# Folding the attention sink into the windowed branch's probability rows, with matching changes to the row tiles and the normaliser

A Trainium2 kernel in Tile, reviewed for correctness before it was run.

## The reference

~~~python
import jax
import jax.numpy as jnp
from jax import lax
import numpy as np
D_MODEL = 1024
BATCH = 1
SEQ = 1024
DEPTH = 1
GRID_W = 64
CTX_LEN = 256
HEAD_DIM = 64
A_HEADS = 8
A_KV_HEADS = 2
A_GROUPS = A_HEADS // A_KV_HEADS
B_HEADS = 8
B_KV_HEADS = 2
B_GROUPS = B_HEADS // B_KV_HEADS
WINDOW = 128
BLOCK = 128
ROPE_THETA = 10000.0
D_FF = 2816
CONV_WIDTH = 3
LN_EPS = 1e-5
QK_EPS = 1e-6
N_MOD = 6
DEEPNORM_ALPHA = (2.0 * DEPTH) ** 0.25
DEEPNORM_BETA = (8.0 * DEPTH) ** -0.25
OFF_QA = 0
OFF_KA = OFF_QA + A_HEADS * HEAD_DIM
OFF_VA = OFF_KA + A_KV_HEADS * HEAD_DIM
OFF_QB = OFF_VA + A_KV_HEADS * HEAD_DIM
OFF_KB = OFF_QB + B_HEADS * HEAD_DIM
OFF_VB = OFF_KB + B_KV_HEADS * HEAD_DIM
OFF_GA = OFF_VB + B_KV_HEADS * HEAD_DIM
OFF_GB = OFF_GA + D_MODEL
IN_COLS = OFF_GB + D_MODEL
kernel_name = "hybrid_window_axial_gqa_convffn_dit_layer"
def _layer_norm(x, g, b):
    xf = x.astype(jnp.float32)
    mu = jnp.mean(xf, axis=-1, keepdims=True)
    var = jnp.mean(jnp.square(xf - mu), axis=-1, keepdims=True)
    return ((xf - mu) * lax.rsqrt(var + LN_EPS) * g + b).astype(x.dtype)
def _qk_rms(t, g):
    tf = t.astype(jnp.float32)
    return (tf * lax.rsqrt(jnp.mean(tf * tf, axis=-1, keepdims=True) + QK_EPS) * g).astype(t.dtype)
def _axial_rope_tables(n_tok, dtype):
    pos = jnp.arange(n_tok, dtype=jnp.int32)
    rows = (pos // GRID_W).astype(jnp.float32)
    cols = (pos % GRID_W).astype(jnp.float32)
    n_freq = HEAD_DIM // 4
    inv_freq = ROPE_THETA ** (-jnp.arange(n_freq, dtype=jnp.float32) / n_freq)
    ang_r = rows[:, None, None] * inv_freq
    ang_c = cols[:, None, None] * inv_freq
    return (jnp.cos(ang_r).astype(dtype), jnp.sin(ang_r).astype(dtype),
            jnp.cos(ang_c).astype(dtype), jnp.sin(ang_c).astype(dtype))
def _rotate_half(t, cos, sin):
    t1, t2 = jnp.split(t, 2, axis=-1)
    return jnp.concatenate([t1 * cos - t2 * sin, t2 * cos + t1 * sin], axis=-1)
def _rope_2d(t, tables):
    cos_r, sin_r, cos_c, sin_c = tables
    t_row, t_col = jnp.split(t, 2, axis=-1)
    return jnp.concatenate([_rotate_half(t_row, cos_r, sin_r), _rotate_half(t_col, cos_c, sin_c)], axis=-1)
def _gqa_scores(q, k):
    return jnp.einsum("bqhgd,bkhd->bhgqk", q, k).astype(jnp.float32) * (HEAD_DIM ** -0.5)
def _gqa_values(p, v):
    return jnp.einsum("bhgqk,bkhd->bqhgd", p.astype(v.dtype), v)
def _sink_softmax(scores, sink):
    sink = sink.astype(jnp.float32)[:, :, None, None]
    m = jnp.maximum(jnp.max(scores, axis=-1, keepdims=True), sink)
    e = jnp.exp(scores - m)
    return e / (jnp.sum(e, axis=-1, keepdims=True) + jnp.exp(sink - m))
def _windowed_attention(q, k, v, k_ctx, v_ctx, sink):
    bsz, n_tok = q.shape[:2]
    pad = ((0, 0), (BLOCK, BLOCK), (0, 0), (0, 0))
    k_pad = jnp.pad(k, pad)
    v_pad = jnp.pad(v, pad)
    ctx_mask = jnp.ones((BLOCK, k_ctx.shape[1]), dtype=bool)
    def one_block(i):
        start = i * BLOCK
        q_blk = lax.dynamic_slice_in_dim(q, start, BLOCK, axis=1)
        k_blk = jnp.concatenate([lax.dynamic_slice_in_dim(k_pad, start, 3 * BLOCK, axis=1), k_ctx], axis=1)
        v_blk = jnp.concatenate([lax.dynamic_slice_in_dim(v_pad, start, 3 * BLOCK, axis=1), v_ctx], axis=1)
        q_pos = start + jnp.arange(BLOCK)
        k_pos = start - BLOCK + jnp.arange(3 * BLOCK)
        band = ((jnp.abs(q_pos[:, None] - k_pos[None, :]) <= WINDOW)
                & (k_pos[None, :] >= 0) & (k_pos[None, :] < n_tok))
        mask = jnp.concatenate([band, ctx_mask], axis=1)
        scores = jnp.where(mask, _gqa_scores(q_blk, k_blk), -jnp.inf)
        return _gqa_values(_sink_softmax(scores, sink), v_blk)
    out = lax.map(one_block, jnp.arange(n_tok // BLOCK))
    return jnp.moveaxis(out, 0, 1).reshape(bsz, n_tok, -1)
def _global_attention(q, k_all, v_all):
    bsz, n_tok = q.shape[:2]
    def one_block(i):
        q_blk = lax.dynamic_slice_in_dim(q, i * BLOCK, BLOCK, axis=1)
        p = jax.nn.softmax(_gqa_scores(q_blk, k_all), axis=-1)
        return _gqa_values(p, v_all)
    out = lax.map(one_block, jnp.arange(n_tok // BLOCK))
    return jnp.moveaxis(out, 0, 1).reshape(bsz, n_tok, -1)
def _merge_branches(o_a, o_b, gate_logits, w_branch_a, w_branch_b, w_out):
    g_a, g_b = jnp.split(jax.nn.sigmoid(gate_logits), 2, axis=-1)
    return (g_a * (o_a @ w_branch_a) + g_b * (o_b @ w_branch_b)) @ w_out
def _context_kv(h_c, w_in, b_in, k_norm_g):
    bsz, n_ctx, _ = h_c.shape
    kv_a = (h_c @ w_in[:, OFF_KA:OFF_QB] + b_in[OFF_KA:OFF_QB]).reshape(bsz, n_ctx, 2 * A_KV_HEADS, HEAD_DIM)
    kv_b = (h_c @ w_in[:, OFF_KB:OFF_GA] + b_in[OFF_KB:OFF_GA]).reshape(bsz, n_ctx, 2 * B_KV_HEADS, HEAD_DIM)
    k_a, v_a = jnp.split(kv_a, 2, axis=2)
    k_b, v_b = jnp.split(kv_b, 2, axis=2)
    return (k_a, v_a, _qk_rms(k_b, k_norm_g), v_b)
def _latent_token_mixer(h, kv_ctx, w_in, b_in, sink, q_norm_g, k_norm_g,
                        w_branch_a, w_branch_b, w_out, rope):
    bsz, n_tok, _ = h.shape
    k_a_c, v_a_c, k_b_c, v_b_c = kv_ctx
    proj = h @ w_in + b_in
    def heads(lo, hi, n):
        return proj[..., lo:hi].reshape(bsz, n_tok, n, HEAD_DIM)
    q_a = _rope_2d(heads(OFF_QA, OFF_KA, A_HEADS), rope).reshape(bsz, n_tok, A_KV_HEADS, A_GROUPS, HEAD_DIM)
    k_a = _rope_2d(heads(OFF_KA, OFF_VA, A_KV_HEADS), rope)
    v_a = heads(OFF_VA, OFF_QB, A_KV_HEADS)
    q_b = _rope_2d(_qk_rms(heads(OFF_QB, OFF_KB, B_HEADS), q_norm_g), rope).reshape(
        bsz, n_tok, B_KV_HEADS, B_GROUPS, HEAD_DIM)
    k_b = _rope_2d(_qk_rms(heads(OFF_KB, OFF_VB, B_KV_HEADS), k_norm_g), rope)
    v_b = heads(OFF_VB, OFF_GA, B_KV_HEADS)
    o_a = _windowed_attention(q_a, k_a, v_a, k_a_c, v_a_c, sink.reshape(A_KV_HEADS, A_GROUPS))
    o_b = _global_attention(q_b, jnp.concatenate([k_b, k_b_c], axis=1), jnp.concatenate([v_b, v_b_c], axis=1))
    return _merge_branches(o_a, o_b, proj[..., OFF_GA:], w_branch_a, w_branch_b, w_out)
def _context_token_mixer(h_c, kv_ctx, w_in, b_in, sink, q_norm_g, w_branch_a, w_branch_b, w_out):
    bsz, n_ctx, _ = h_c.shape
    k_a_c, v_a_c, k_b_c, v_b_c = kv_ctx
    q_a = (h_c @ w_in[:, OFF_QA:OFF_KA] + b_in[OFF_QA:OFF_KA]).reshape(bsz, n_ctx, A_KV_HEADS, A_GROUPS, HEAD_DIM)
    q_b = _qk_rms((h_c @ w_in[:, OFF_QB:OFF_KB] + b_in[OFF_QB:OFF_KB]).reshape(bsz, n_ctx, B_HEADS, HEAD_DIM),
                  q_norm_g).reshape(bsz, n_ctx, B_KV_HEADS, B_GROUPS, HEAD_DIM)
    gate_logits = h_c @ w_in[:, OFF_GA:] + b_in[OFF_GA:]
    o_a = _gqa_values(_sink_softmax(_gqa_scores(q_a, k_a_c), sink.reshape(A_KV_HEADS, A_GROUPS)), v_a_c)
    o_b = _gqa_values(jax.nn.softmax(_gqa_scores(q_b, k_b_c), axis=-1), v_b_c)
    return _merge_branches(o_a.reshape(bsz, n_ctx, -1), o_b.reshape(bsz, n_ctx, -1), gate_logits,
                           w_branch_a, w_branch_b, w_out)
def _conv_ffn(h, w_up, conv_w, conv_b, w_down):
    u = h @ w_up
    half = CONV_WIDTH // 2
    u = lax.conv_general_dilated(u, conv_w[:, None, :], window_strides=(1,), padding=((half, half),),
                                 dimension_numbers=("NWC", "WIO", "NWC"),
                                 feature_group_count=u.shape[-1]) + conv_b
    gate, val = jnp.split(u, 2, axis=-1)
    return (jax.nn.silu(gate) * val) @ w_down
def setup_inputs(seed: int = 0) -> dict:
    key = jax.random.key(seed)
    ks = jax.random.split(key, 24)
    f32 = jnp.float32
    def normal(k, shape, scale):
        return jax.random.normal(k, shape, f32) * scale
    L = DEPTH
    return {
        "x": normal(ks[0], (BATCH, SEQ, D_MODEL), 1.0),
        "c": normal(ks[1], (BATCH, D_MODEL), 1.0),
        "ctx": normal(ks[2], (BATCH, CTX_LEN, D_MODEL), 1.0),
        "c_ctx": normal(ks[3], (D_MODEL,), 1.0),
        "w_mod": normal(ks[4], (L, D_MODEL, N_MOD * D_MODEL), 0.5 * D_MODEL ** -0.5),
        "b_mod": normal(ks[5], (L, N_MOD * D_MODEL), 0.02),
        "w_in": normal(ks[6], (L, D_MODEL, IN_COLS), D_MODEL ** -0.5),
        "b_in": normal(ks[7], (L, IN_COLS), 0.02),
        "attn_sink": normal(ks[8], (L, A_HEADS), 0.5),
        "q_norm_g": 1.0 + normal(ks[9], (L, HEAD_DIM), 0.05),
        "k_norm_g": 1.0 + normal(ks[10], (L, HEAD_DIM), 0.05),
        "w_branch_a": normal(ks[11], (L, A_HEADS * HEAD_DIM, D_MODEL), (A_HEADS * HEAD_DIM) ** -0.5),
        "w_branch_b": normal(ks[12], (L, B_HEADS * HEAD_DIM, D_MODEL), (B_HEADS * HEAD_DIM) ** -0.5),
        "w_out": normal(ks[13], (L, D_MODEL, D_MODEL), DEEPNORM_BETA * D_MODEL ** -0.5),
        "ln1_g": 1.0 + normal(ks[14], (L, D_MODEL), 0.05),
        "ln1_b": normal(ks[15], (L, D_MODEL), 0.02),
        "w_up": normal(ks[16], (L, D_MODEL, 2 * D_FF), D_MODEL ** -0.5),
        "conv_w": normal(ks[17], (L, CONV_WIDTH, 2 * D_FF), CONV_WIDTH ** -0.5),
        "conv_b": normal(ks[18], (L, 2 * D_FF), 0.02),
        "w_down": normal(ks[19], (L, D_FF, D_MODEL), DEEPNORM_BETA * D_FF ** -0.5),
        "ln2_g": 1.0 + normal(ks[20], (L, D_MODEL), 0.05),
        "ln2_b": normal(ks[21], (L, D_MODEL), 0.02),
    }
def reference(x, c, ctx, c_ctx, w_mod, b_mod, w_in, b_in, attn_sink, q_norm_g, k_norm_g,
              w_branch_a, w_branch_b, w_out, ln1_g, ln1_b, w_up, conv_w, conv_b, w_down,
              ln2_g, ln2_b):
    n_tok = x.shape[1]
    rope = _axial_rope_tables(n_tok, x.dtype)
    for l in range(DEPTH):
        last = l == DEPTH - 1
        mod = jax.nn.silu(c) @ w_mod[l] + b_mod[l]
        shift1, scale1, gate1, shift2, scale2, gate2 = jnp.split(mod[:, None, :], N_MOD, axis=-1)
        n_mod_c = 2 if last else N_MOD
        mod_c = jax.nn.silu(c_ctx) @ w_mod[l, :, :n_mod_c * D_MODEL] + b_mod[l, :n_mod_c * D_MODEL]
        mods_c = jnp.split(mod_c, n_mod_c)
        h_c = ctx * (1.0 + mods_c[1]) + mods_c[0]
        kv_ctx = _context_kv(h_c, w_in[l], b_in[l], k_norm_g[l])
        h = x * (1.0 + scale1) + shift1
        y = _latent_token_mixer(h, kv_ctx, w_in[l], b_in[l], attn_sink[l], q_norm_g[l], k_norm_g[l],
                                w_branch_a[l], w_branch_b[l], w_out[l], rope)
        x = _layer_norm(DEEPNORM_ALPHA * x + gate1 * y, ln1_g[l], ln1_b[l])
        h = x * (1.0 + scale2) + shift2
        y = _conv_ffn(h, w_up[l], conv_w[l], conv_b[l], w_down[l])
        x = _layer_norm(DEEPNORM_ALPHA * x + gate2 * y, ln2_g[l], ln2_b[l])
        if not last:
            y_c = _context_token_mixer(h_c, kv_ctx, w_in[l], b_in[l], attn_sink[l], q_norm_g[l],
                                       w_branch_a[l], w_branch_b[l], w_out[l])
            ctx = _layer_norm(DEEPNORM_ALPHA * ctx + mods_c[2] * y_c, ln1_g[l], ln1_b[l])
            h_c = ctx * (1.0 + mods_c[4]) + mods_c[3]
            y_c = _conv_ffn(h_c, w_up[l], conv_w[l], conv_b[l], w_down[l])
            ctx = _layer_norm(DEEPNORM_ALPHA * ctx + mods_c[5] * y_c, ln2_g[l], ln2_b[l])
    return x
_drawn_inputs = setup_inputs
def setup_inputs(seed=0):
    import zlib
    import numpy as np
    out = dict(_drawn_inputs(seed))
    spreads = {}
    factors = {'ctx': 8.0,
     'c_ctx': 4.175,
     'b_mod': 6.204,
     'b_in': 8.0,
     'attn_sink': 8.0,
     'q_norm_g': 8.0,
     'k_norm_g': 8.0,
     'w_branch_a': 3.036,
     'ln1_b': 2.857,
     'conv_b': 8.0,
     'ln2_b': 2.756}
    for name, (base, spread) in spreads.items():
        noise = np.random.default_rng([zlib.crc32(name.encode()), seed]).standard_normal(out[name].shape)
        drawn = base * np.exp(spread * noise) if base else spread * noise
        out[name] = jnp.asarray(drawn.astype(out[name].dtype))
    for name, factor in factors.items():
        out[name] = (out[name] * factor).astype(out[name].dtype)
    return out
~~~

## The kernel before

This version passed the check below.

Parts that the change does not touch are left out, as marked.

~~~python
from contextlib import ExitStack
import concourse.bass as bass
import concourse.tile as tile
from concourse import mybir
from concourse._compat import with_exitstack
F32 = mybir.dt.float32
R32 = mybir.dt.float32r
AF = mybir.ActivationFunctionType
ALU = mybir.AluOpType
AX = mybir.AxisListType
P = 128
D = 1024
T = 1024
NC = 256
KT = 8
NT = 8
HD = 64
NK = T + NC
FF = 2816
NF = FF // P
GRID = 64
LN_EPS = 1e-5
QK_EPS = 1e-6
ALPHA = 2.0 ** 0.25
HALF = 512
FBIG = 3.0e38
POOL_LO = (3,), (2, 6)
PLAG = 1, 2
VL = 1
NXT = 17
LAG = 3, 3
FILL = (18, 25), (25, 31)
XPOS = 2
SPAN = 0.8, 0.85
# ... lines 35 to 38 left out
NCL = 3
LN2_S = slice(0, 512), slice(512, 768), slice(768, 1024)
S1 = 0, 1
KVB = 2
GORD = 3, 4, 4, 1, 4
PWB = 5
DAH = 3
D3AT = (7, 5), (7, 9), (4, 1), (4, 4), (4, 7), (4, 10), (5, 2)
NXS = 5
RAWB = 3
OTP = (0, 0),
OTO = (0, 0), (0, 1), (1, 0), (1, 1)
OTK = 4
PSU = 6, 7, 2, 3, 4, 5, 0, 1
PSO = 4, 5, 0, 1, 7, 6, 2, 3
UE = "vector", "vector", "vector", "vector", "vector", "gpsimd", "gpsimd"
LN2_P = 2, 2, 2
GAP = 1
NWARM = 28
WRING = 4
LN1_S = slice(0, 512), slice(512, 768), slice(768, 1024)
VOFF = 0.0
VSPAN = 1.0
VSC = 0, 1
DNS = {u0 + 2 * n + (u0 == 20): (n, j0, j1) for u0, j0, j1 in ((16, 0, 4), (20, 4, 8), (24, 8, 11)) for n in range(3)}
# ... lines 64 to 70 left out
):
    nc = tc.nc
    PSUM = bass.MemoryType.PSUM
# ... lines 74 to 85 left out
    const = ctx.enter_context(tc.tile_pool(name="const", bufs=1, side="left"))
    def ctile(shape, dt, name):
        return const.tile(shape, dt, tag=name, name=name)
# ... lines 89 to 93 left out
    negsink = ctile([P, 8], F32, "negsink")
    sinkb = ctile([P, 8], F32, "sinkb")
    bgc = ctile([P, 16], F32, "bgc")
    ln1c = ctile([P, 16], F32, "ln1c")
# ... lines 98 to 108 left out
    dpool = ctx.enter_context(tc.tile_pool(name="dpool", bufs=1, space=bass.MemoryType.DRAM))
    NH = NF // 2
    td = [dpool.tile([P, 4, HALF], F32, tag=f"td{j}", name=f"td{j}") for j in range(NH)]
    g2d = [dpool.tile([P, T], F32, tag=f"g2{j}", name=f"g2d{j}") for j in range(NH)]
    zd = [dpool.tile([P, T], F32, tag=f"zd{f}", name=f"zd{f}") for f in range(KT)]
    sgd = [dpool.tile([P, T], F32, tag=f"sg{f}", name=f"sgd{f}") for f in range(2 * KT)]
    hp = tc.alloc_tile_pool(name="hp", bufs=1, side="left", reuse_waits="tile")
    hfree = [(hp, f"H{n}") for n in range(19)]
    hslot = {}
    def ht(name, shape=(P, T), dt=F32):
        hslot[name] = pool, tag = hfree.pop(0)
        return pool.tile(list(shape), dt, tag=tag, name=name, bufs=1)
# ... lines 121 to 123 left out
    qp = tc.alloc_tile_pool(name="qp", bufs=1, side="right", reuse_waits="tile")
    maskr = qp.tile([P, 2, P], R32, tag="mask", name="maskr")
    ph1 = tc.alloc_tile_pool(name="ph1", bufs=1, side="right", reuse_waits="tile")
    ps1 = tc.alloc_tile_pool(name="ps1", bufs=8, space=PSUM, reuse_waits="tile")
    def acc_tile(name, dt=F32):
        return ps1.tile([P, 512], dt, tag="acc", name=name)
    ropet = ht("ropet", (P, 2, NT, HD))
    ropec, ropes = ropet[:, 0], ropet[:, 1]
    gcol = ph1.tile([P, 2, HD], F32, tag="gcol", name="gcol")
    def pw(name, shape=(P, 512), dt=F32):
        return ph1.tile(list(shape), dt, tag="pw", name=name, bufs=PWB)
    def raw(name):
        return ph1.tile([P, 512], F32, tag="raw", name=name, bufs=RAWB)
    def wsplit(wr, nm, le="vector"):
        wh = ph1.tile([P, 512], R32, tag="wp", name=f"wh{nm}", bufs=8)
        wl = ph1.tile([P, 512], R32, tag="wp", name=f"wl{nm}", bufs=8)
        split(wr, wh, wl, nc.scalar, getattr(nc, le))
        return wh, wl
    def bias_tile(src, nm):
        b = ph1.tile([P, 512], F32, tag="bias", name=nm, bufs=2)
        nc.sync.dma_start(b, src.partition_broadcast(P))
        return b
    hTp = tc.alloc_tile_pool(name="hTp", bufs=1, side="right", reuse_waits="tile")
    sc, scc = ht("sc"), ht("scc")
    rows = {}
    def spread_load(src, n, engs):
        rows[n] = ht(f"row{n}")
        hput(f"row{n}")
        for m, eng in enumerate(engs):
            w = P // len(engs)
# ... lines 154 to 156 left out
    def tmp(name):
        t = ht(name)
        hput(name)
        return t
    def mod(w, row, bias, o):
        nc.vector.tensor_tensor_reduce(out=w, in0=w, in1=row, scale=1.0, scalar=bias, op0=ALU.mult, op1=ALU.add,
                                       accum_out=o)
    hT = []
    Q = {}
# ... lines 166 to 189 left out
    def modulate(k):
        last = k + 1 == KT
        if k:
            if not last:
                w0.append([ph1.tile([P, 512], R32, tag="wp", name=f"w{a}qb{k + 1}", bufs=8) for a in "hl"])
# ... lines 195 to 197 left out
        hh = hTp.tile([P, T], R32, tag="hT", name=f"hh{k}", bufs=16)
        hl = hTp.tile([P, T], R32, tag="hT", name=f"hl{k}", bufs=16)
# ... lines 200 to 206 left out
        if k == 0:
            product(1, 0)
            w = [ph1.tile([P, 512], R32, tag="wp", name=f"w{a}qb0", bufs=8) for a in "hl"]
# ... lines 210 to 226 left out
    E = mybir.EngineType
# ... lines 228 to 265 left out
    def constants():
# ... lines 267 to 272 left out
        nc.sync.dma_start(mtmp[:, 0:2 * P], mask_in)
        nc.sync.dma_start(sinkb, sink.partition_broadcast(P))
        nc.sync.dma_start(ln1c, ln1)
        nc.sync.dma_start(ln2c, ln2)
    def prepare():
        nc.vector.tensor_scalar(out=gcol[:, 0], in0=gcol[:, 0], scalar1=0.125, scalar2=None, op0=ALU.mult)
        nc.vector.tensor_copy(maskr.rearrange("p a b -> p (a b)"), mtmp[:, 0:2 * P])
        nc.vector.tensor_copy(identr, ident)
        nc.vector.tensor_scalar(out=negsink, in0=sinkb, scalar1=-1.0, scalar2=None, op0=ALU.mult)
    def bc(ap, H):
        return ap.unsqueeze(1).to_broadcast([P, H, HD])
# ... lines 284 to 304 left out
    def rms_scale(x3, H, nm, sq, ss=None, late=False):
        if not late:
            rms_square(x3, sq)
        if ss is None:
            ss = ph1.tile([P, 8], F32, tag="ss", name=f"ss{nm}", bufs=4)[:, 0:H]
# ... lines 310 to 329 left out
    def qpost(br, t):
# ... lines 331 to 337 left out
        def s1():
            st["tb"] = ph1.tile([P, 2, HD], F32, tag="tb", name=f"tbq{t}", bufs=4)
# ... lines 340 to 356 left out
    KL, KC, VT = [], [], []
    def kv_alloc():
        KL.extend(ht(f"KL{h}", dt=R32) for h in range(4))
        KC.append(ht("KC", (P, 4, NC), R32))
        VT.extend(ht(f"VT{t}", (P, 2, 4, P), R32) for t in range(5))
    def kv_post(t, kv):
        st = {}
        kb = kv[:, 128:256].rearrange("p (h d) -> p h d", d=HD)
        def s1():
# ... lines 366 to 370 left out
            st["ss"] = rms_scale(kb, 2, f"k{t}", tp[3])
            if t < NT:
                st["tb"] = ph1.tile([P, 2, HD], F32, tag="tb", name=f"tbk{t}", bufs=4)
                gfold(st["tb"], 1, t, nc.vector)
                rope(nc.vector, kv[:, 0:128], kv[:, 0:128], 2, ropec[:, t], ropes[:, t], f"ka{t}", tp[0], tp[1])
            nc.gpsimd.tensor_tensor(out=vt[:, :, HD:P], in0=v3, in1=vt[:, :, 0:HD].bitcast(F32), op=ALU.subtract)
        def s2():
            rms_apply(kb, 2, st["ss"])
            tp = st["tp"]
            if t < NT:
                tb = st["tb"]
                rope(nc.vector, kv[:, 128:256], kv[:, 128:256], 2, tb[:, 0], tb[:, 1], f"kb{t}", tp[2], tp[3])
            else:
                nc.gpsimd.tensor_tensor(out=kb, in0=kb, in1=bc(gcol[:, 1], 2), op=ALU.mult)
            st["ks"] = ks = pw(f"ks{t}", (P, 4, P), R32)
            k3 = kv[:, 0:256].rearrange("p (h d) -> p h d", d=HD)
            split(k3, ks[:, :, 0:HD], ks[:, :, HD:P], nc.vector, nc.vector)
        def s3():
            ks = st["ks"]
            tr = acc_tile(f"ktr{t}", R32).rearrange("p (h q) -> p h q", h=4)
            for h in range(4):
                nc.tensor.transpose(tr[:, h], ks[:, h], identr)
            if t < NT:
                for h in range(4):
                    (nc.vector.tensor_copy if t == NT - 1 else nc.scalar.copy)(KL[h][:, t * P:(t + 1) * P], tr[:, h])
            else:
                nc.scalar.copy(KC[0][:, :, (t - NT) * P:(t - NT + 1) * P], tr)
        return [s1] + [lambda: None] * GAP + [s2, s3]
    class Unit:
        def __init__(self, br, i, g):
            self.br, self.i, self.g = br, i, g
            self.id = f"{br}_{i}_{g}"
            if br == 1:
                self.k0, self.w, self.nc_ = 0, T, 2
                self.kt = list(range(10))
            else:
                w = [j for j in (i - 1, i, i + 1) if 0 <= j < NT]
                self.k0, self.w, self.nc_ = w[0] * P, len(w) * P, 1
                self.kt = w + [8, 9]
            self.pc = {}
        def qprep(self, mk=None):
            nm = self.id
            q3 = qtile(self.br, self.i)[:, self.g * 256:(self.g + 1) * 256].rearrange("p (h d) -> p h d", d=HD)
            qs = qp.tile([P, 4, P], R32, tag="qs", name=f"qs{nm}", bufs=1)
            split(q3, qs[:, :, 0:HD], qs[:, :, HD:P], nc.gpsimd, nc.gpsimd)
            tr = (mk or pt_tile)(f"qtr{nm}", R32)
            for h in range(4):
                nc.tensor.transpose(tr[:, h * P:(h + 1) * P], qs[:, h], identr)
            q1 = qp.tile([P, 512], R32, tag="q1", name=f"q1{nm}", bufs=2)
            q2 = qp.tile([P, 512], R32, tag="q2", name=f"q2{nm}", bufs=2)
            nc.scalar.copy(q1, tr)
            nc.sync.dma_start(q2[0:HD].bitcast(F32), q1[HD:P].bitcast(F32))
            nc.sync.dma_start(q2[HD:P].bitcast(F32), q1[0:HD].bitcast(F32))
            self.q = q1, q2
        def qk(self, o, h, ks, stop=True):
            hs = slice(h * P, (h + 1) * P)
            nc.tensor.matmul(o, self.q[0][:, hs], ks, start=True, stop=False)
            nc.tensor.matmul(o, self.q[1][:, hs], ks, start=False, stop=stop)
        def begin(self):
            self.nm = small(f"nm_{self.id}", (P, 4))
            self.sm = small(f"sm_{self.id}", (P, 4))
            self.other = negsink[:, self.g * 4:self.g * 4 + 4]
        def qscale(self, t):
            return t[:, self.i, self.g * 4:self.g * 4 + 4]
        def lat(self, h):
            kh = self.br * 2 + self.g
            s = None if self.w == 256 and h in S1 else s_tile(f"s{self.id}_{h}")
            if s is None:
                s = pt_tile(f"s{self.id}_{h}")
                self.qk(s[:, 0:256], h, KL[kh][:, self.k0:self.k0 + 256], False)
                if self.i == 0:
                    nc.tensor.matmul(s[:, 128:256], identr, maskr[:, 1], start=False, stop=True)
                else:
                    nc.tensor.matmul(s[:, 0:128], identr, maskr[:, 0], start=False, stop=True)
                self.qk(s[:, 256:512], h, KC[0][:, kh])
                o = s
            elif self.br == 1:
                for c in (0, 512):
                    self.qk(s[:, c:c + 512], h, KL[kh][:, c:c + 512])
                o = s
            else:
                w = self.w
                l = s[:, 512 - w:512]
                self.qk(l, h, KL[kh][:, self.k0:self.k0 + w], False)
                if w == 384:
                    nc.tensor.matmul(l.rearrange("p (a b) -> p a b", b=P)[:, 0::2, :], identr, maskr,
                                     start=False, stop=True)
                elif self.i == 0:
                    nc.tensor.matmul(l[:, 128:256], identr, maskr[:, 1], start=False, stop=True)
                else:
                    nc.tensor.matmul(l[:, 0:128], identr, maskr[:, 0], start=False, stop=True)
                self.qk(s[:, 512:512 + NC], h, KC[0][:, kh])
                o = s[:, 512 - w:512 + NC]
            hs = slice(h, h + 1)
            if self.br:
                p = self.pc[h]
                row, out = p, p[:, 0:T]
            else:
                if h % 2 == 0:
                    self.pair = p_tile(f"p{self.id}_{h}").rearrange("p (a b) -> p a b", a=2)
                out = row = self.pair[:, h % 2, 0:self.w + NC]
            nc.vector.tensor_scalar(out=out, in0=o, scalar1=self.qscale(nqs)[:, hs] if self.br else -1.0,
                                    scalar2=self.other[:, hs], op0=ALU.mult, op1=ALU.min, accum_out=self.nm[:, hs])
            nc.scalar.activation(row, row, AF.Exp, bias=self.nm[:, hs], scale=-1.0, accum_out=self.sm[:, hs])
            self.pc[h] = row
        def cxp(self, h0):
            kh = self.br * 2 + self.g
            s = pt_tile(f"sx{self.id}_{h0}")
            for n, h in enumerate((h0, h0 + 1)):
                self.qk(s[:, n * NC:(n + 1) * NC], h, KC[0][:, kh])
            for n, h in enumerate((h0, h0 + 1)):
                hs = slice(h, h + 1)
                self.pc[h] = p = p_tile(f"p{self.id}_{h}")
                nc.vector.tensor_scalar(out=p[:, T:NK], in0=s[:, n * NC:(n + 1) * NC], scalar1=self.qscale(nqs)[:, hs],
                                        scalar2=FBIG, op0=ALU.mult, op1=ALU.min, accum_out=self.other[:, hs])
        def norm(self):
            hc = slice(self.g * 4, self.g * 4 + 4)
            f = small(f"f_{self.id}", (P, 4))
            nc.vector.tensor_tensor(out=f, in0=self.nm, in1=sinkb[:, hc], op=ALU.add)
            nc.scalar.activation(f, f, AF.Exp)
            nc.vector.tensor_tensor(out=self.sm, in0=self.sm, in1=f, op=ALU.add)
            nc.vector.reciprocal(self.sm, self.sm)
        def rows(self):
            tr = pt_tile(f"str{self.id}")
            nc.tensor.transpose(tr[0:4, 0:P], self.sm, ident)
            self.rb = att.tile([P, 2, P], F32, tag="rb", name=f"rb{self.id}", bufs=2)
            row = self.rb[0:4, 0]
            if self.br:
                nc.vector.reciprocal(row, tr[0:4, 0:P])
            else:
                nc.scalar.copy(row, tr[0:4, 0:P])
            dn = dpool.tile([4, P], F32, tag=f"dn{self.id}", name=f"dn{self.id}")
            tokens.append(f"dn{self.id}")
            nc.sync.dma_start(dn, row)
            for a in range(2):
                nc.sync.dma_start(self.rb[a * HD:(a + 1) * HD],
                                  dn.rearrange("(b a) q -> a b q", a=2)[a].partition_broadcast(HD))
        def score_steps(self):
            steps = [lambda h=h: self.lat(h) for h in range(4)]
            if not self.br:
                return steps + [self.norm]
            steps.insert(2, lambda: self.cxp(2))
            return steps
        def context(self):
            self.begin()
            if self.br:
                self.other = small(f"nmc_{self.id}", (P, 4))
                self.cxp(0)
        def pslice(self, h, n):
            return self.pc[h][:, n * P:(n + 1) * P]
        def value_steps(self):
            nm, kt = self.id, self.kt
            vh = self.br * 2 + self.g
            last = self.id == f"1_{NT - 1}_1"
            parts = {}
            def tr_step(n):
                tr = pt_tile(f"ptr{nm}_{n}")
                for h in range(4):
                    nc.tensor.transpose(tr[:, h * P:(h + 1) * P], self.pslice(h, n), ident)
                hi = att.tile([P, 512], R32, tag="pth", name=f"pth{nm}_{n}", bufs=4)
                lo = att.tile([P, 512], R32, tag="ptl", name=f"ptl{nm}_{n}", bufs=4)
                pooled = n in POOL_LO[self.br] and not last
                if pooled:
                    rw = side_tile()
                    nc.scalar.copy(rw, tr)
                    split(rw, hi, lo, nc.gpsimd, nc.gpsimd)
                else:
                    nc.scalar.copy(hi, tr)
                    nc.vector.tensor_tensor(out=lo, in0=tr, in1=hi.bitcast(F32), op=ALU.subtract)
                parts[n] = hi, lo
                return pooled
            def av_step(n):
                first = self.left == len(kt)
                self.left -= 1
                if first:
                    self.av = ps2.tile([P, 512], F32, tag="av", name=f"av{nm}")
                hi, lo = parts.pop(n)
                v = VT[kt[n] // 2][:, kt[n] % 2, vh]
                nc.tensor.matmul(self.av, v, hi, start=first, stop=False)
                nc.tensor.matmul(self.av, v, lo, start=False, stop=self.left == 0)
            def out_step():
                av = self.av
                avs = side_tile()
                nc.scalar.copy(avs, av)
                up = att.tile([HD, 512], F32, tag="up", name=f"up{nm}", bufs=1)
                nc.gpsimd.tensor_scalar(out=up, in0=avs[HD:P], scalar1=1.0, scalar2=0.0, op0=ALU.mult, op1=ALU.add)
                ot = att.tile([P, 2, P], F32, tag="ot", name=f"ot{nm}", bufs=1)
                oe = nc.gpsimd if self.br and not last else nc.vector
                for h in range(2):
                    oe.tensor_tensor(out=ot[h * HD:(h + 1) * HD],
                                     in0=avs[0:HD].rearrange("p (a b q) -> p a b q", b=2, q=P)[:, :, h],
                                     in1=up.rearrange("p (a b q) -> p a b q", b=2, q=P)[:, :, h], op=ALU.add)
                nc.gpsimd.tensor_tensor(out=ot, in0=ot, in1=self.rb, op=ALU.mult)
                hf = self.i // 4
                qs = slice((self.i % 4) * P, (self.i % 4 + 1) * P)
                split(ot, otile(self.br, hf, 0, self.g)[:, :, qs], otile(self.br, hf, 1, self.g)[:, :, qs],
                      nc.gpsimd, nc.gpsimd)
            def step(ns):
                pooled = [tr_step(n) for n in ns]
                for n, pl in zip(ns, pooled):
                    clk[0] += 1
                    avq.append((self, n, clk[0] + LAG[self.br] + (PLAG[self.br] if pl else 0)))
                    av_issue()
            self.left = len(kt)
            self.av_step, self.out_step = av_step, out_step
            g = 1 + self.br
            steps = [lambda n=n: step(range(n, n + g)) for n in range(0, len(kt), g)]
            steps.insert(3 if self.br else 2 if self.i else len(steps), self.rows)
            return steps
    tokens = []
    sd = {}
    def wd_sums(n, j0, j1):
        def a(r, c):
            return w_dn[c * NH + j0:c * NH + j1][:, :, 4 * r:4 * r + 4].rearrange("n p f q -> p n (f q)")
        def put(key, src, *more):
            tag = tokens.pop()
            t = dpool.tile([P, j1 - j0, HALF], F32, tag=tag, name=f"sd{key}_{j0}")
            for j in range(j0, j1):
                sd[key, j] = t[:, j - j0]
# ... lines 590 to 605 left out
    def fetch_raw():
        while raws[0] < len(rawq) and raws[0] - raws[1] < RAWB:
# ... lines 608 to 617 left out
            if NT in tiles:
                cx = ph1.tile([P, NC], F32, tag="cx", name=f"cx{k}", bufs=2)
                nc.sync.dma_start(cx, ctxT[k])
            rawt[key] = wr, cx
    def prefetch(gi, k):
# ... lines 623 to 637 left out
        if cx is not None:
            nc.scalar.activation(cx, cx, AF.Identity, bias=modx[:, k:k + 1], scale=modx[:, 8 + k:9 + k])
            c = [ph1.tile([P, NC], R32, tag="ch", name=f"c{a}{k}", bufs=4) for a in "hl"]
# ... lines 641 to 648 left out
    def fetch():
        n = len(fetched)
        if n < total:
            pool, tag = wring[n % WRING]
            w = pool.tile([P, T], F32, tag=tag, name=f"wml{n}", bufs=1)
            nc.sync.dma_start(w, wmodT[late[n][0]])
            fetched.append(w)
    def mods(us):
        span[0] += us
        while done[0] < min(int(total * span[0] / span[1] + 0.01), total):
            col, row, o = late[done[0]]
            fetch()
            mod(fetched[done[0]], row, bmc[:, col:col + 1], o)
            done[0] += 1
            if done[0] == total:
# ... lines 664 to 667 left out
    def gate(f, hf):
# ... lines 669 to 674 left out
        if done[0] < total:
            if hf == 0:
                pool, tag = sring[f % 2]
                sgp[0] = pool.tile([P, 2, HALF], F32, tag=tag, name=f"sg{f}", bufs=1)
            sg = sgp[0][:, hf]
        else:
            sg = ph1.tile([P, HALF], F32, tag="sg", name=f"sg{f}_{hf}", bufs=2)
# ... lines 682 to 689 left out
    def side_step():
        turn[0] += 1
        n = 0 if slow[0] and turn[0] % 2 else 1
        run = flight + queue[:n]
        del queue[:n]
        flight.clear()
        for t in run:
            t.pop(0)()
            if t:
                flight.append(t)
    order = []
    for gi, n in zip((2, 3, 0, 1, None), GORD):
        order += [("g", gates.pop(0)) for _ in range(n)]
        if gi is not None:
            order += [(gi, k) for k in range(KT)]
    rawq += [(gi, k, a) for gi, k in order for a in ((0, 1) if gi == "g" else (0,))]
    fetch_raw()
    for _ in range(WRING // 2):
        fetch()
    constants()
    bias_qa = bias_tile(b_qa, "bias_qa")
    ahead = [2 if gi in (0, 2, 3) else 4 for gi, _ in order]
    span[1] = sum(6 * KT if gi == "g" else 1.5 * len(groups[gi][2])
                  for gi, _ in order[:order.index((0, KT - 1)) + 1])
    nxt = 0
    for n, (gi, k) in enumerate(order):
        if (gi, k) == (0, 0):
            loads.close()
            bias_kv = bias_tile(b_kv, "bias_kv")
        if gi != "g":
            fetch_raw()
        while nxt < len(order) and sum(ahead[n:nxt + 1]) <= 8:
            prefetch(*order[nxt])
            nxt += 1
        if gi == "g":
            for hf in (0, 1):
                last = gate(k, hf)
                mods(3 * KT)
                if not turn[0]:
                    prepare()
                    nc.vector.tensor_scalar(out=bias_qa, in0=bias_qa, scalar1=0.125, scalar2=None, op0=ALU.mult)
                side_step()
                if hf == 0:
                    fetch_raw()
            continue
        nm, src, tiles = groups[gi]
        if k == 0:
            acc = {t: acc_tile(f"acc{nm}{t}") for t in tiles}
            slow[0] = gi > 1
        w, c = ready.pop((gi, k))
        for t in tiles:
            if t < NT:
                s = slice(t * P, (t + 1) * P)
                a = hT[k][0][:, s], hT[k][1][:, s]
            else:
                s = slice((t - NT) * P, (t - NT + 1) * P)
                a = c[0][:, s], c[1][:, s]
            mm3(acc[t], a, w, k == 0, k == KT - 1)
        mods(1.5 * len(tiles))
        if k == KT - 1:
            for t in sorted(tiles, key=lambda t: (t < NT, t)):
                if gi < 2:
                    kv = ph1.tile([P, 512], F32, tag="kv", name=f"kv{t}", bufs=KVB)
                    nc.vector.tensor_tensor(out=kv, in0=acc[t], in1=bias_kv, op=ALU.add)
                    queue.append(kv_post(t, kv))
                else:
                    q_evac(0, t, acc[t], bias_qa)
                    queue.append(qpost(0, t))
            if gi == 0:
                queue += [[lambda u=u: units[u].qprep(acc_tile)] for u in (0, 1)]
        elif not slow[0] or k % 2:
            side_step()
    while queue or flight:
        side_step()
    hput("ropet")
    zero = ph1.tile([P, 4], F32, tag="zero", name="zero")
    nc.vector.tensor_scalar(out=zero, in0=last[:, 0:4], scalar1=-(2.0 ** 100), scalar2=None, op0=ALU.min)
    nc.scalar.activation(zero, zero, AF.Exp)
    nc.gpsimd.tensor_tensor(out=sinkb[:, 0:4], in0=sinkb[:, 0:4], in1=zero, op=ALU.add)
    hTp.release()
    ph1.release()
    ps1.release()
    opool = tc.alloc_tile_pool(name="opool", bufs=1, side="left", reuse_waits="tile")
    O = {}
    def otile(br, hf, hl, g):
        key = br, hf, hl, g
        if key not in O:
            O[key] = opool.tile([P, 2, HALF], R32, tag="O", name="O%d%d%d%d" % key, bufs=12)
        return O[key]
    att = tc.alloc_tile_pool(name="att", bufs=1, side="right", reuse_waits="tile")
    ps2 = tc.alloc_tile_pool(name="ps2", bufs=1, space=PSUM, reuse_waits="tile")
    def pt_tile(name, dt=F32):
        return ps2.tile([P, 512], dt, tag="pt", name=name, bufs=3)
    def s_tile(name):
        return ps2.tile([P, T], F32, tag="s", name=name, bufs=2)
    def s_half(name):
        return s_tile(name)[:, 0:HALF]
    def p_tile(name):
        return att.tile([P, NK], F32, tag="p", name=name, bufs=8)
    side = ht("side", (P, 2, 512))
    turn = [0]
    def side_tile():
        turn[0] ^= 1
        return side[:, turn[0]]
    def small(name, shape):
        return att.tile(list(shape), F32, tag=name.split("_")[0], name=name,
                        bufs=4)
    avq = []
    clk = [0]
    def av_issue(flush=False):
        while avq:
            u = avq[0][0]
            c = [e for e in avq if e[0] is u and (flush or e[2] <= clk[0])]
            if not c:
                return
            e = min(c, key=lambda e: e[2])
            avq.remove(e)
            u.av_step(e[1])
            if u.left == 0:
                u.out_step()
    bT = {}
    def branch_steps(br, wsrc, halves, wpool, engs, f2s=range(4)):
        steps = []
        w = {}
        def ld(f, key):
            l = wpool.tile([P, 4, P], R32, tag="wlo", name=f"lwb{br}_{key}", bufs=1)
            r = wpool.tile([P, 4, P], F32, tag="wraw", name=f"rwb{br}_{key}", bufs=1)
            nc.sync.dma_start(r, wsrc[f // 2][:, (f % 2) * 4:(f % 2) * 4 + 4])
            h = wpool.tile([P, 4, P], R32, tag="whl", name=f"hwb{br}_{key}", bufs=2)
            split(r, h, l, *engs)
            w[f] = h, l
        def grp(f, hf, mk):
            if (br, f) not in bT:
                bT[br, f] = ht(f"bT{br}_{f}")
            b = bT[br, f][:, hf * HALF:(hf + 1) * HALF]
            nc.sync.dma_start(b, sgd[br * KT + f][:, hf * HALF:(hf + 1) * HALF])
            wh, wl = w[f]
            ps = mk(f"b{br}_{f}_{hf}")
            for j in range(4):
                a = O[br, hf, 0, j // 2][:, j % 2], O[br, hf, 1, j // 2][:, j % 2]
                mm3(ps, (wh[:, j], wl[:, j]), a, j == 0, j == 3)
            nc.vector.tensor_tensor(out=b, in0=ps, in1=b, op=ALU.mult)
        fs = [f for f2 in f2s for f in (2 * f2, 2 * f2 + 1)]
        steps.append(lambda: [ld(f, f"{f}_{halves[0]}") for f in fs[:2]])
        for n, f in enumerate(fs):
            for hf in halves:
                mk = s_half if br and f % 2 and hf else pt_tile
                steps.append(lambda f=f, hf=hf, mk=mk: grp(f, hf, mk))
            if n + 2 < len(fs):
                steps.append(lambda f=fs[n + 2]: ld(f, f"{f}_{halves[0]}"))
        return steps
    def done(br, i, g):
        if g and i % 2:
            hput(f"Q{br}_{i - 1}")
        if g and i == NT - 1:
            hput(f"KL{br * 2}", f"KL{br * 2 + 1}")
    fill = []
    nu = len(units)
    vq = []
    for u in range(nu + 1):
        vs, fs = [], []
        while vq and (vq[0] <= u - VL or vq[0] >= 16 or u >= 17):
            vs += units[vq.pop(0)].value_steps()
        ss = []
        if u < nu:
            ss = units[u].score_steps()
            if u + 2 < nu:
                ss.append(units[u + 2].qprep)
        if u == 31:
            first = branch_steps(1, w_b, (0, 1), att, (nc.gpsimd, nc.gpsimd), (0,))
            first[0]()
        for hf, (u0, u1) in enumerate(FILL):
            if u == u0:
                fill += branch_steps(0, w_a, (hf,), att, (nc.gpsimd, nc.gpsimd))
                ends = [n * (u1 - u0) / len(fill) for n in range(len(fill))]
            if u0 <= u < u1:
                fs = [fill.pop(0) for e in ends if u - u0 <= e < u - u0 + 1]
        if u < nu:
            ss = [units[u].context] + ss
        seq = []
        for lst, of, sp in ((ss, 0.0, SPAN[u >= 17]), (vs, VOFF, VSPAN), (fs, 0.0, 1.0)):
            for n, st_ in enumerate(lst):
                seq.append((of + sp * (n + 0.5) / len(lst), st_))
        for _, st_ in sorted(seq, key=lambda e: e[0]):
            st_()
        if u in DNS:
            wd_sums(*DNS[u])
        if u < nu:
            vq.append(u)
            done(units[u].br, units[u].i, units[u].g)
    av_issue(True)
    nc.sync.dma_start(cvw, conv)
    nc.sync.dma_start(cvb, convb)
    hput("KC", "side", *[f"VT{t}" for t in range(5)])
    def weight(src, nm, n=8, tag="w", he=None, le=None, rtag="raw"):
        if rtag:
            r = post.tile([P, 8, P], F32, tag=rtag, name=f"r{nm}", bufs=3)[:, 0:n]
# ... lines 887 to 892 left out
        else:
            pool = wq if tag == "w" else post
            h, l = (pool.tile([P, 8, P], R32, tag=tag, name=f"{a}{nm}", bufs=4)[:, 0:n] for a in "hl")
# ... lines 896 to 903 left out
    ps2.release()
    att.release()
    qp.release()
    za = tc.alloc_tile_pool(name="za", bufs=1, side="right", reuse_waits="tile")
    wq = tc.alloc_tile_pool(name="wq", bufs=1, side="right", reuse_waits="tile")
    ps3 = tc.alloc_tile_pool(name="ps3", bufs=1, space=PSUM, reuse_waits="tile")
    hfree += [(za, f"Z{n}") for n in range(16)]
    def tm(name, dt=F32, w=T):
        return post.tile([P, w], dt, tag="m", name=name, bufs=4)
    def big(name):
        return ps3.tile([P, T], F32, tag="big", name=name, bufs=3)
    def sml(name, w=512):
        return ps3.tile([P, w], F32, tag="sml", name=name, bufs=2)
# ... lines 917 to 971 left out
    post = tc.alloc_tile_pool(name="post", bufs=1, side="left", reuse_waits="tile")
# ... lines 973 to 977 left out
    def tiny(name):
        return post.tile([P, 8], F32, tag="tiny", name=name, bufs=6)
# ... lines 980 to 1013 left out
    def ln_steps(zs, zq, s, nm, emit, first, gap, gap1, gap2, each, pm=2, order=range(KT)):
# ... lines 1015 to 1036 left out
        def cast():
# ... lines 1038 to 1042 left out
            mean = post.tile([P, HALF], F32, tag="mrs", name=f"mb{nm}", bufs=2)[:, 0:w]
# ... lines 1044 to 1126 left out
    def ring(name, shape, dt=R32, which=None):
        pool, tag = ((wq, "w"), (post, "wd"))[npair[0] % 2 if which is None else which]
        npair[0] += which is None
        return pool.tile(list(shape), dt, tag=tag, name=name, bufs=4)
    def wring(src, nm, n=8, le=None, which=None):
        r = post.tile([P, 8, P], F32, tag="raw", name=f"r{nm}", bufs=3)[:, 0:n]
# ... lines 1133 to 1178 left out
    def dload(p, k, mk):
# ... lines 1180 to 1183 left out
        r = pool.tile([P, 2, HALF], F32, tag=tag, name=f"rd{p}_{k}", bufs=bufs)
# ... lines 1185 to 1241 left out
    def conv_in(j, gv):
        if gv == 0:
            hslot[f"c0_{j}"] = pool, tag = cs[j % 2]
            t = pool.tile([P, T], F32, tag=tag, name=f"c0_{j}", bufs=1)
# ... lines 1246 to 1273 left out
    MAN = {mybir.EngineType.DVE, mybir.EngineType.Activation, mybir.EngineType.Pool}
# ... lines 1275 to 1302 left out
    ps3 = tc.alloc_tile_pool(name="ps3u", bufs=1, space=PSUM, reuse_waits="tile")
    ubanks = list(PSU)
    def bank(name):
        n = ubanks.pop(0)
        ubanks.append(n)
        return ps3.tile([P, HALF], F32, tag=f"u{n}", name=name)
    for n in range(8):
        ps3.tile([P, HALF], F32, tag=f"u{n}", name=f"u{n}")
    def wload(j):
        wraw[j] = [post.tile([P, 8, P], F32, tag="raw", name=f"ru{gv}_{j}", bufs=3) for gv in (0, 1)]
# ... lines 1313 to 1325 left out
    def pairs(j, *names):
        for n in names:
# ... lines 1328 to 1331 left out
            t = wtile[j, n] = pool.tile([P, 2, HALF], R32, tag=tag, name=f"w{n}_{j}", bufs=4)
# ... lines 1333 to 1342 left out
    def up_tile(j):
# ... lines 1344 to 1348 left out
        tg = pool.tile([P, T], F32, tag=tag, name=f"tg{j}", bufs=1)
# ... lines 1350 to 1402 left out
    ps4 = tc.alloc_tile_pool(name="ps4", bufs=1, space=PSUM, reuse_waits="tile")
    banks = list(PSO)
    def sml(name, w=512):
        n = banks.pop(0)
        banks.append(n)
        return ps4.tile([P, w], F32, tag=f"r{n}", name=name)
    for n in range(8):
        ps4.tile([P, 512], F32, tag=f"r{n}", name=f"r{n}")
# ... lines 1411 to 1414 left out
    def product(p):
        tags = sides[nside[0] % 2]
        nside[0] += 1
        acc = [ps4.tile([P, HALF], F32, tag=f"r{n}", name=f"p{p}_{f}") for f, n in enumerate(tags)]
# ... lines 1419 to 1433 left out
    nmod = post.tile([P, 8], F32, tag="nmod", name="nmod")
# ... lines 1435 to 1496 left out
    def pst(n, name):
        return ps4.tile([P, HALF], F32, tag=f"r{n}", name=name)
# ... lines 1499 to 1503 left out
    zero4 = post.tile([P, 8], F32, tag="zero4", name="zero4")
# ... lines 1505 to 1556 left out
    sv = [post.tile([P, 2 * nt], F32, tag=f"{n}l", name=f"{n}l") for n in ("mv", "m2", "rs")]
# ... lines 1558 to 1587 left out
def _arrange(i):
# ... lines 1589 to 1603 left out
    def tiles(w):
        k, n = w.shape
        return w.reshape(k // P, P, n // P, P).transpose(2, 1, 0, 3)
    def pair(w):
        t = tiles(w)
        return t.reshape(4, 2, P, 4, P).transpose(0, 2, 1, 3, 4).reshape(4, P, 8, P)
# ... lines 1610 to 1623 left out
    a = dict(
        xT=A(x.T).reshape(KT, P, T),
        ctxT=A(ctx.T).reshape(KT, P, NC),
        c_row=A(np.asarray(i["c"])[0]),
        cc_row=A(np.asarray(i["c_ctx"])),
# ... lines 1629 to 1640 left out
        kg=A(np.asarray(i["k_norm_g"])[0]),
        w_a=A(pair(np.asarray(i["w_branch_a"])[0])),
        w_b=A(pair(np.asarray(i["w_branch_b"])[0])),
        w_out=A(tiles(np.asarray(i["w_out"])[0])),
        ln1=A(np.concatenate([col(np.asarray(i["ln1_g"])[0]), col(np.asarray(i["ln1_b"])[0])], 1)),
# ... lines 1646 to 1665 left out
def kernel(**inputs):
# ... lines 1667 to 1672 left out
    for name, a in _arrange(inputs).items():
        arrays[f"in_{name}_dram"] = a
        args[name] = nc.dram_tensor(f"in_{name}_dram", a.shape, _mybir.dt.from_np(a.dtype), kind="ExternalInput").ap()
    out = nc.dram_tensor("out_0_dram", (KT, P, T), _mybir.dt.float32, kind="ExternalOutput").ap()
# ... lines 1677 to 1681 left out
~~~

## The change

The windowed branch needs the sink's exponential in the softmax denominator. Instead of a separate add, a small Exp and another add in `norm`, each windowed row gets one more column holding the negated sink. The Exp that already runs over the row then produces the sink term and adds it through `accum_out`. Row tiles grow by two elements so that each half of a pair has room for the column, and `norm` shrinks to one reciprocal.

~~~diff
--- before.py
+++ after.py
@@ -465,11 +465,14 @@
             if self.br:
                 p = self.pc[h]
                 row, out = p, p[:, 0:T]
             else:
+                n = self.w + NC
                 if h % 2 == 0:
                     self.pair = p_tile(f"p{self.id}_{h}").rearrange("p (a b) -> p a b", a=2)
-                out = row = self.pair[:, h % 2, 0:self.w + NC]
+                    nc.gpsimd.tensor_scalar(out=self.pair[:, :, n], in0=sinkb[:, self.g * 4 + h:self.g * 4 + h + 2], scalar1=-1.0,
+                                            scalar2=0.0, op0=ALU.mult, op1=ALU.add)
+                row, out = (self.pair[:, h % 2, 0:m] for m in (n + 1, n))
             nc.vector.tensor_scalar(out=out, in0=o, scalar1=self.qscale(nqs)[:, hs] if self.br else -1.0,
                                     scalar2=self.other[:, hs], op0=ALU.mult, op1=ALU.min, accum_out=self.nm[:, hs])
             nc.scalar.activation(row, row, AF.Exp, bias=self.nm[:, hs], scale=-1.0, accum_out=self.sm[:, hs])
             self.pc[h] = row
@@ -479,17 +482,12 @@
             for n, h in enumerate((h0, h0 + 1)):
                 self.qk(s[:, n * NC:(n + 1) * NC], h, KC[0][:, kh])
             for n, h in enumerate((h0, h0 + 1)):
                 hs = slice(h, h + 1)
-                self.pc[h] = p = p_tile(f"p{self.id}_{h}")
+                self.pc[h] = p = p_tile(f"p{self.id}_{h}")[:, 0:NK]
                 nc.vector.tensor_scalar(out=p[:, T:NK], in0=s[:, n * NC:(n + 1) * NC], scalar1=self.qscale(nqs)[:, hs],
                                         scalar2=FBIG, op0=ALU.mult, op1=ALU.min, accum_out=self.other[:, hs])
         def norm(self):
-            hc = slice(self.g * 4, self.g * 4 + 4)
-            f = small(f"f_{self.id}", (P, 4))
-            nc.vector.tensor_tensor(out=f, in0=self.nm, in1=sinkb[:, hc], op=ALU.add)
-            nc.scalar.activation(f, f, AF.Exp)
-            nc.vector.tensor_tensor(out=self.sm, in0=self.sm, in1=f, op=ALU.add)
             nc.vector.reciprocal(self.sm, self.sm)
         def rows(self):
             tr = pt_tile(f"str{self.id}")
             nc.tensor.transpose(tr[0:4, 0:P], self.sm, ident)
@@ -784,9 +782,9 @@
         return ps2.tile([P, T], F32, tag="s", name=name, bufs=2)
     def s_half(name):
         return s_tile(name)[:, 0:HALF]
     def p_tile(name):
-        return att.tile([P, NK], F32, tag="p", name=name, bufs=8)
+        return att.tile([P, NK + 2], F32, tag="p", name=name, bufs=8)
     side = ht("side", (P, 2, 512))
     turn = [0]
     def side_tile():
         turn[0] ^= 1
~~~

## The check

The check is the build for the chip, then a run in the instruction-level simulator with its race detector on. The run must end, and the outputs must be finite and agree with the reference within bounds. The ways it can end:

A. it passes
B. a data race: two accesses to the same memory (SBUF, PSUM or DRAM) that nothing orders, a PSUM bank conflict among them
C. a semaphore race: a wait that different increments can meet, or an increment or clear that is not ordered with a wait and can change what the wait sees
D. deadlock or hang: instructions wait on each other for ever, whether the build finds the cycle, the simulator stops, or the run times out
E. NaN or inf turns up in an output or on the way
F. wrong values: finite, but they differ from the reference by more than the check allows
G. a read of memory that was never written or still holds another tile's data, or an access out of bounds
H. the build refuses the kernel: no space, an operand or instruction that the hardware rules do not allow, or a check of the builder such as low-precision accumulation
I. the chip stops the program with an error

## The review, before the run

**Row layout.** `p_tile` is now `[P, NK + 2]`, 1282 floats, so `(a b)` with `a=2` gives `b = 641`. In `lat`, `n = self.w + NC` is 640 for a three-block window and 512 at the two edges, so index `n` is at most 640 and stays inside its half. `out` is `0:n`, which matches `o` (`s[:, 512 - w:512 + NC]`, or the 512-wide `pt` tile). `row` is `0:n + 1`. Safe.

**Uninitialised reads.** The Exp reads `n + 1` columns. VectorE writes `0:n`. The GpSimd `tensor_scalar` on even `h` writes column `n` of both halves, covering the following odd head. `score_steps` runs h as 0, 1, 2, 3, so both pairs are made in time. Input and output are both `[P, 2]`. Safe.

**Values.** The column holds `-sink`. The Exp with `scale=-1.0, bias=nm` gives `exp(sink + nm)`, the term the old `f` held. `nm` still starts from `negsink` and reduces with min over `out` alone, so the maximum still includes the sink once. `sm` now includes the sink term once, and `norm` no longer adds it. The slice `self.g * 4 + h : +2` selects the same heads as `negsink[:, self.g * 4:...]` with `hs`. The exponent is never positive, so nothing overflows.

**Readers of the row.** `pslice` reads `n * P:(n + 1) * P` for `len(kt)` blocks, which is exactly `w + NC` columns. The sink column never reaches the value product. The second half starts 2564 bytes in, which is 4-byte aligned, as the fp32 operand rule (the Trainium skill, "SBUF — State Buffer") requires.

**Global branch.** `p_tile(...)[:, 0:NK]` keeps `row` at 1280 columns, so the two spare floats are neither read nor summed. `norm` is not in its steps.

**Ordering.** GpSimd and VectorE write disjoint bytes of the pair. The Exp reads both, and Tile derives both waits. While ScalarE works in place on bytes 0–2563 of half 0, VectorE may write half 1 from byte 2564; they do not overlap. `sinkb[:, 0:4]` is last written by the GpSimd add of `zero`, traced before the units, and the new read follows it. That makes the early g = 0 Exps wait for the last gate's Exp, which is traced earlier, so no cycle results.

**Slots.** A pair's first write moves from VectorE to GpSimd and no longer depends on scores, so it can run ahead. Tiles of tag `p` are still first written in code order. Windowed units use two tiles each: units u and u−1 need four of eight. Unit 16 beside unit 15 needs six. Global units need 4 + 4 = 8, as before. A waiting GpSimd write needs only transposes from earlier value steps, which do not depend on it. No deadlock found. PSUM tiles and hand-written semaphores are unchanged.

**Engine rules.** GpSimd touches only SBUF. A mult/add `tensor_scalar` already runs there for `up`. The 641-element step lies along the free dimension.

**Least trusted: SBUF space.** Each `p` tile grows from 5120 to 5128 bytes. With 32-byte padding that is 5152, or +256 bytes over eight slots. Dropping tag `f` returns 4 × 32 = 128, so `att` grows by a net 128 bytes per partition.

The visible tiles come to roughly 77,824 for `hp`, 49,152 for `opool`, 11,264 for `qp` and 71,168 for the old `att`, about 209,400 in all. Usable space is about 212,992. Constants must fit in the remaining 3.5 KB. Identities, conv weights and modulation columns plausibly take about 3 KB, though most of their declarations are not shown. The margin is thin, but 128 bytes probably fits.

Chances: A 79%, B 3%, C 1%, D 3%, E 1%, F 2%, G 1%, H 9%, I 1%.

Forecast: A.

## The result

The version passed the check. It also gave the right result on a Trainium2 chip.

## An earlier try

An earlier version of this change read memory that it had not written, or went out of bounds:

~~~text
RuntimeError: Attempt to read data for sbuf tensor p1_0_0_0_4960 (id: 806) accessed memory that's potentially conflicting with
  - p0_6_0_0_4478 (line 786, id: 729)
~~~

From that version to this one:

~~~diff
--- before.py
+++ after.py
@@ -463,33 +463,33 @@
                 o = s[:, 512 - w:512 + NC]
             hs = slice(h, h + 1)
             if self.br:
                 p = self.pc[h]
                 row, out = p, p[:, 0:T]
             else:
                 n = self.w + NC
                 if h % 2 == 0:
                     self.pair = p_tile(f"p{self.id}_{h}").rearrange("p (a b) -> p a b", a=2)
-                    nc.gpsimd.tensor_scalar(out=self.pair[:, :, n], in0=self.other[:, h:h + 2], scalar1=1.0,
+                    nc.gpsimd.tensor_scalar(out=self.pair[:, :, n], in0=sinkb[:, self.g * 4 + h:self.g * 4 + h + 2], scalar1=-1.0,
                                             scalar2=0.0, op0=ALU.mult, op1=ALU.add)
                 row, out = (self.pair[:, h % 2, 0:m] for m in (n + 1, n))
             nc.vector.tensor_scalar(out=out, in0=o, scalar1=self.qscale(nqs)[:, hs] if self.br else -1.0,
                                     scalar2=self.other[:, hs], op0=ALU.mult, op1=ALU.min, accum_out=self.nm[:, hs])
             nc.scalar.activation(row, row, AF.Exp, bias=self.nm[:, hs], scale=-1.0, accum_out=self.sm[:, hs])
             self.pc[h] = row
         def cxp(self, h0):
             kh = self.br * 2 + self.g
             s = pt_tile(f"sx{self.id}_{h0}")
             for n, h in enumerate((h0, h0 + 1)):
                 self.qk(s[:, n * NC:(n + 1) * NC], h, KC[0][:, kh])
             for n, h in enumerate((h0, h0 + 1)):
                 hs = slice(h, h + 1)
-                self.pc[h] = p = p_tile(f"p{self.id}_{h}")
+                self.pc[h] = p = p_tile(f"p{self.id}_{h}")[:, 0:NK]
                 nc.vector.tensor_scalar(out=p[:, T:NK], in0=s[:, n * NC:(n + 1) * NC], scalar1=self.qscale(nqs)[:, hs],
                                         scalar2=FBIG, op0=ALU.mult, op1=ALU.min, accum_out=self.other[:, hs])
         def norm(self):
             nc.vector.reciprocal(self.sm, self.sm)
         def rows(self):
             tr = pt_tile(f"str{self.id}")
             nc.tensor.transpose(tr[0:4, 0:P], self.sm, ident)
             self.rb = att.tile([P, 2, P], F32, tag="rb", name=f"rb{self.id}", bufs=2)
             row = self.rb[0:4, 0]
~~~

## Which parts matter

Each of these was run through the same check:

- the change without its part at lines 469 to 471 (from `if h % 2 == 0:`) of the kernel before: passed the check
- the change without its part at lines 483 to 483 (from `self.pc[h] = p = p_tile(f"p{self.id}_{h}")`) of the kernel before: read memory that it had not written, or went out of bounds ("RuntimeError: Attempt to read data for sbuf tensor p1_0_0_0_4960 (id: 806) accessed memory that's potentially conflicting with /   - p0_6_0_0_4478 (line 786, id: 729)")
- the change without its part at lines 788 to 788 (from `return att.tile([P, NK], F32, tag="p", name=name, bufs=8)`) of the kernel before: was refused by the build ("IndexError: index 640 for dimension 2 is out of range [0, 640) for [128, 2, 640]. Note bass does not support negative indexing. /   line 1676, in kernel: layer_kernel(tc, out=out, **args) /   line 872, in layer_kernel: st_()")

## Why

**The tail of the global rows.** The windowed and global branches share tag `p`, and `p_tile` now gives `[P, NK + 2]`, 1282 columns. A global row is filled by two writers: `cxp` writes `p[:, T:NK]` and `lat` writes `p[:, 0:T]`. Nothing writes columns 1280 and 1281.

The Exp takes `row`, which for this branch is `p` itself. What keeps it off the tail is `self.pc[h] = p = p_tile(f"p{self.id}_{h}")[:, 0:NK]`. The run without that slice stops with the message of the earlier try: a read of `p1_0_0_0` meets bytes of `p0_6_0_0`.

The names fit a count, assuming the windowed units come first in order of `i` and `g` (the unit list is left out). Windowed units make two `p` tiles each, so `p0_6_0_0` is tile 24 counted from zero and `p1_0_0_0` is tile 32. They are eight apart, which is `bufs=8`. The unwritten tail still belonged to the slot's previous tile.

**The width.** With three blocks, `n = self.w + NC` is 640. Half of 1280 columns has no index 640, and the run with the old width was refused with "index 640 for dimension 2 is out of range [0, 640)". With 1282 columns each half has 641. Edge units use `n` = 512 and would have fitted the old tile.

**The windowed rows.** The Exp reads `n + 1` columns. VectorE fills `0:n`. The GpSimd `tensor_scalar` under `if h % 2 == 0:` fills column `n` of both halves, before the Exp of either head in code order. Tile orders the Exp after both writers. Because `n` follows `self.w`, edge rows take their extra column at 512. A column fixed at 640 would leave 512 unwritten there (not run).

`out` stops at `n`, so the min in `accum_out` runs over the scores, with `self.other` as its start, and not over the extra column. `pslice` reads whole 128-column blocks, `len(kt)` of them, and so ends at `n`. The sink column never enters the value product.

**The earlier try's other difference.** It read `self.other[:, h:h + 2]` with `scalar1=1.0`, where `other` is a slice of `negsink`. This version reads `sinkb` with `scalar1=-1.0`. Both give the negated sink, if the `zero` added to `sinkb[:, 0:4]` underflows to 0, as an Exp of at most -(2.0 ** 100) should. Dropping the slice alone brings back the old message, so the slice accounts for that failure. Going back to `self.other` alone was not run.

**The sink term itself.** By the code it is `exp(sink + nm)`, counted once through `accum_out=self.sm[:, hs]`. The check does not confirm this. The version without the part at lines 469 to 471 keeps the shortened `norm`, so the sink is nowhere in its sum, and it passed. The bounds do not see the term on these inputs.

A likely reason is that the drawn scores are large beside the sink, with `ctx` scaled by 8.0, so that `exp(sink - m)` is tiny. That was not run. A wrong sign, wrong head or double count in this column might therefore pass too (not run).

## On a chip

The result on Trainium2 was right, so the build runs there and no wrong order of accesses showed in that result. A right result does not by itself prove the order; the race detector's pass covers it in the simulator. The value of the sink term stays open: a version whose sum lacks it also passed the simulator check, and nothing shown says that the chip comparison was sharper. This rests on the runs above and the code.

## The review in hindsight

The forecast was right. One step that decided it was the global branch: `[:, 0:NK]` "keeps `row` at 1280 columns, so the two spare floats are neither read nor summed". The run without the slice shows that the pass needs this line. The row-layout step, index at most 640 in halves of 641, is confirmed by the refused build with the old width.

The review put least trust in SBUF space, where its estimate had to lean on declarations that are left out; its judgement that the tiles probably fit was right. The shared tag was the sharper edge, and the review settled it correctly, if briefly.

The real weakness is that it worked out the sink algebra and gave wrong values 2% without asking whether the check could see the term at all. The algebra agrees with the code, but the run without the sink column passed, so the pass does not prove it.

## What to carry to other kernels

When a shared tile tag is widened for one user, look at every other user that takes the whole tile. A spare tail that nobody writes must stay out of the reach of a reader like the Exp here, as the run without `[:, 0:NK]` shows. Take the largest index over all trips against the new width, since edge trips may fit where middle ones do not. When a term moves from one place to another, try the kernel with the term left out: if that passes too, a pass does not show that the term is right, and the check needs inputs that make the term matter.
